# A change to a kernel

A Trainium2 kernel in Tile. Each change is traced through the code before it is run; then its result is given, and at the end why.

## The inputs

From the reference program:

~~~python
D_MODEL = 1024
BATCH = 1
SEQ = 1024
DEPTH = 2
DEC_BATCH = 8
DEC_SEQ = 4
PAST_LEN = 8192
PAGE_SIZE = 128
N_A_LAYERS = DEPTH // 2
N_B_LAYERS = DEPTH - N_A_LAYERS
GROUP_SIZE = 16
N_GROUPS = D_MODEL // GROUP_SIZE
STATE_N = 64
HEAD_DIM = 64
N_HEADS = D_MODEL // HEAD_DIM
N_KV_HEADS = 4
Q_PER_KV = N_HEADS // N_KV_HEADS
WINDOW = 128
D_FF = 4 * D_MODEL
EPS = 1e-6
DT_MIN = 1e-3
DT_MAX = 1e-1
F32 = jnp.float32
kernel_name = "yoco_s5_swa_sink_decoder_step"
_drawn_inputs = setup_inputs
def setup_inputs(seed: int = 0) -> dict:
    key = jax.random.key(seed)
    ks = jax.random.split(key, 32)
    def nrm(k, shape, scale):
        return jax.random.normal(k, shape, F32) * scale
    n_idx = jnp.arange(STATE_N, dtype=F32)
    a_shape = (N_A_LAYERS, N_GROUPS, STATE_N)
    return {
        "x_prompt": nrm(ks[0], (BATCH, SEQ, D_MODEL), 1.0),
        "x_sample": nrm(ks[1], (DEC_BATCH, DEC_SEQ, D_MODEL), 1.0),
        "state_ssm_re": nrm(ks[2], (N_A_LAYERS, DEC_BATCH, N_GROUPS, STATE_N), 0.5),
        "state_ssm_im": nrm(ks[3], (N_A_LAYERS, DEC_BATCH, N_GROUPS, STATE_N), 0.5),
        "cache_k": nrm(ks[4], (DEC_BATCH, WINDOW, N_KV_HEADS, HEAD_DIM), 1.0),
        "cache_v": nrm(ks[5], (DEC_BATCH, WINDOW, N_KV_HEADS, HEAD_DIM), 1.0),
        "norm_mix": 1.0 + nrm(ks[6], (DEPTH, D_MODEL), 0.02),
        "norm_ffn": 1.0 + nrm(ks[7], (DEPTH, D_MODEL), 0.02),
        "ssm_a_re": -0.5 + nrm(ks[8], a_shape, 0.01),
        "ssm_a_im": math.pi * n_idx + nrm(ks[9], a_shape, 0.01),
        "ssm_log_dt": jax.random.uniform(ks[10], (N_A_LAYERS, N_GROUPS), F32,
                                         minval=math.log(DT_MIN), maxval=math.log(DT_MAX)),
        "ssm_b_re": nrm(ks[11], (N_A_LAYERS, N_GROUPS, STATE_N, GROUP_SIZE), (2 * GROUP_SIZE) ** -0.5),
        "ssm_b_im": nrm(ks[12], (N_A_LAYERS, N_GROUPS, STATE_N, GROUP_SIZE), (2 * GROUP_SIZE) ** -0.5),
        "ssm_c_re": nrm(ks[13], (N_A_LAYERS, N_GROUPS, GROUP_SIZE, STATE_N), (2 * STATE_N) ** -0.5),
        "ssm_c_im": nrm(ks[14], (N_A_LAYERS, N_GROUPS, GROUP_SIZE, STATE_N), (2 * STATE_N) ** -0.5),
        "ssm_d": nrm(ks[15], (N_A_LAYERS, D_MODEL), 0.5),
        "ssm_w_glu": nrm(ks[16], (N_A_LAYERS, D_MODEL, 2 * D_MODEL), D_MODEL ** -0.5),
        "kv_norm": 1.0 + nrm(ks[17], (D_MODEL,), 0.02),
        "w_kv": nrm(ks[18], (D_MODEL, 2 * N_KV_HEADS * HEAD_DIM), D_MODEL ** -0.5),
        "k_norm": 1.0 + nrm(ks[19], (HEAD_DIM,), 0.02),
        "w_q": nrm(ks[20], (N_B_LAYERS, D_MODEL, N_HEADS * HEAD_DIM), D_MODEL ** -0.5),
        "q_norm": 1.0 + nrm(ks[21], (N_B_LAYERS, HEAD_DIM), 0.02),
        "attn_sinks": nrm(ks[22], (N_B_LAYERS, N_HEADS), 0.5),
        "w_o": nrm(ks[23], (N_B_LAYERS, N_HEADS * HEAD_DIM, D_MODEL), (N_HEADS * HEAD_DIM) ** -0.5),
        "w_up": nrm(ks[24], (DEPTH, D_MODEL, D_FF), D_MODEL ** -0.5),
        "w_down": nrm(ks[25], (DEPTH, D_FF, D_MODEL), D_FF ** -0.5),
    }
def setup_inputs(seed=0):
    import zlib
    import numpy as np
    out = dict(_drawn_inputs(seed))
    spreads = {}
    factors = {'ssm_a_re': 14.255, 'kv_norm': 2.865, 'k_norm': 2.827, 'q_norm': 8.0, 'attn_sinks': 8.0}
    for name, (base, spread) in spreads.items():
        noise = np.random.default_rng([zlib.crc32(name.encode()), seed]).standard_normal(out[name].shape)
        drawn = base * np.exp(spread * noise) if base else spread * noise
        out[name] = __import__('jax').numpy.asarray(drawn.astype(out[name].dtype))
    for name, factor in factors.items():
        out[name] = (out[name] * factor).astype(out[name].dtype)
    return out
~~~

## The kernel

This version passes the check below. Parts that the changes do not touch are left out, as marked.

~~~python
import math
from contextlib import ExitStack
import numpy as np
from concourse import mybir
import concourse.bass as bass
F=mybir.dt.float32; R=mybir.dt.float32r; I32=mybir.dt.int32
AF=mybir.ActivationFunctionType; OP=mybir.AluOpType
P=128; D=1024; NT=1056; NB=352; NH=528; KT=8; DFF=4096; EPS=1e-6
G=64; LC=8; NCH=128
SLOT=2176
TOK=[128*j for j in range(8)]+[NT-P]
NEG=-1e30
# ... lines 13 to 39 left out
    return dict(cst=c,nd=nd,ns=ns,sel=sel)
class Core:
    def __init__(self, ctx, tc, I, consts):
# ... lines 43 to 59 left out
        self.ex=g.tile([P,1216],F,name="ex"); self.ex2=g.tile([P,256],F,name="ex2")
# ... lines 61 to 70 left out
        self.rtok=self.sm(9)
        self.wi=0; self.wfree=None
    def psum(self, **tags):
        self.pools.close()
        self.pp={t:self.pools.enter_context(self.tc.tile_pool(name="ps_"+t,bufs=n,space=bass.MemoryType.PSUM,reuse_waits="tile")) for t,n in tags.items()}
# ... lines 76 to 79 left out
    def slot(self, i, dt=F, shape=(P,SLOT)):
        return self.g.tile(list(shape),dt,name=f"S{i}",tag=f"S{i}")
    def wt(self, i, dt=F, shape=(P,1024)):
        return self.g.tile(list(shape),dt,name=f"W{i}",tag=f"W{i}")
# ... lines 84 to 87 left out
        self.rbc=self.rt[:,0:NT]; self.tqa=self.rt[:,NT:2464]
# ... lines 89 to 91 left out
    def load(self, i, ap, kt, m):
        t=self.wt(i,F,(P,kt,m))
        self.nc.sync.dma_start(t,ap)
        return t
    def split(self, i, raw, gam=None, eng=None):
        nc=self.nc; kt,m=raw.shape[1],raw.shape[2]
        hi=self.wt(3+i,R,(P,kt,m)); lo=self.wt(6+i,R,(P,kt,m))
# ... lines 99 to 107 left out
    def prep(self, jobs):
        raws={}; ws={}; wid={}; lru=[0,1,2]
        at={}
        for i,j in enumerate(jobs):
            if j.get('w') is None: continue
            c=j.get('wid',lru[0]); lru.remove(c); lru.append(c); wid[i]=c
            at.setdefault(i-j.get('la',3),[]).append((0,i))
            at.setdefault(i-j.get('sa',2),[]).append((1,i))
        def loads(k):
            for o,i in at.get(k,[]):
                if o==0: raws[i]=self.load(wid[i],*jobs[i]['w'])
        def splits(k):
            for o,i in at.get(k,[]):
                if o==1: ws[i]=self.split(wid[i],raws.pop(i),jobs[i].get('gam'),jobs[i].get('eng'))
        return jobs,ws,loads,splits
    def run(self, st):
        jobs,ws,loads,splits=st
        prev=None
        for i,j in enumerate(jobs):
            loads(i)
            if 'pre' in j: j['pre']()
            if prev is not None: prev()
            if 'mid' in j: j['mid']()
            splits(i)
            prev=j['mm'](ws.pop(i,None))
        if prev is not None: prev()
    def acc_tile(self):
        return [self.bank("acc") for _ in range(3)]
    late=()
    def mm_tile(self, ps, hi, lo, c0, X, start=True, stop=True, mid=None, kts=None, K=None):
        nc=self.nc; K=K or len(X)
        for k in (kts if kts is not None else range(K)):
            if self.late and k: self.late.pop(0)()
            if len(self.late)>4: self.late.pop(0)()
            if mid is not None: mid(k)
            x=X[k]
            for part,w in ((0,hi),(1,hi),(0,lo)):
                wk=w[:,k,c0:c0+P]
                for nb in range(3):
                    nc.tensor.matmul(ps[nb][:,:NB],wk,x[:,part,nb*NB:(nb+1)*NB],
                        start=start and k==0 and part==0 and w is hi, stop=stop and k==K-1 and w is lo)
    def mm_last(self, ps, hi, lo, c0, X):
        for nb in range(3):
            for k,x in enumerate(X):
                if self.late and k: self.late.pop(0)()
                for part,w in ((0,hi),(1,hi),(0,lo)):
                    self.nc.tensor.matmul(ps[nb][:,:NB],w[:,k,c0:c0+P],x[:,part,nb*NB:(nb+1)*NB],start=k==0 and part==0 and w is hi,stop=k==len(X)-1 and w is lo)
    def nb(self,ap,i): return ap[:,i*NB:(i+1)*NB]
# ... lines 156 to 161 left out
    def xpart(self, x, t, gam, p, eng=None):
        nc=self.nc
        if gam is None:
            if p==0: nc.scalar.copy(t[:,0,:],x)
            else: (eng or nc.vector).tensor_tensor(t[:,1,:],x,t[:,0,:].bitcast(F),op=OP.subtract)
        else:
            if p==0: nc.scalar.mul(t[:,0,:],x,gam)
            else: nc.vector.scalar_tensor_tensor(t[:,1,:],x,gam,t[:,0,:].bitcast(F),op0=OP.mult,op1=OP.subtract)
    def xsq(self, x, first, tmp=None):
        nc=self.nc; tmp=self.sqx if tmp is None else tmp
        if first: nc.scalar.square(self.acc,x)
        else:
            nc.scalar.square(tmp,x)
            nc.vector.tensor_tensor(self.acc,self.acc,tmp,op=OP.add)
    def rms_tok(self):
        nc=self.nc
        ps=self.bank()
        for j in range(9):
            nc.tensor.matmul(ps[:,j:j+1],self.acc[:,TOK[j]:TOK[j]+P],self.ones,start=True,stop=True)
        r=self.rtok
        nc.vector.tensor_scalar(r,ps[:,:9],1.0/D,EPS,op0=OP.mult,op1=OP.add)
        nc.gpsimd.tensor_tensor(r,r,self.mhalf[:,:9],op=OP.pow)
        return r
    def bcast_tok(self, r, dst):
        nc=self.nc
        for j0,n in ((0,4),(4,4),(8,1)):
            ps=self.bank()
            for j in range(j0,j0+n):
                nc.tensor.transpose(ps[:,(j-j0)*P:(j-j0+1)*P],r[:,j:j+1].to_broadcast([P,P]),self.ident)
            if n>1: nc.scalar.copy(dst[:,j0*P:(j0+n)*P],ps)
            else: nc.scalar.copy(dst[:,1024:1056],ps[:,96:128])
    def mlp(self, w_up, w_down, X, H, final, first_mid=None):
        nc=self.nc; jobs=[]; kr=3 if first_mid else 1
        hs={}; first=[]
        free=list(H)
        def up(i):
            def mm(w):
                ps=self.acc_tile()
                def mid(k):
                    if i==0 and first_mid: first_mid(k)
                    if i==1 and k==kr: self.rms_tok()
                    if i==1 and k==kr+3: self.bcast_tok(self.rtok,self.rbc)
                self.mm_tile(ps,w[0],w[1],0,X,mid=mid)
                def evac():
                    c=free.pop(0); s=self.hl(c); hs[i]=(c,s)
                    for nb in range(3):
                        sl=slice(nb*NB,(nb+1)*NB)
                        t=self.tmp(); q=self.tmp()
                        nc.vector.scalar_tensor_tensor(t,ps[nb][:,:NB],0.0,self.rbc[:,sl],op0=OP.max,op1=OP.mult)
                        nc.scalar.square(s[:,0,sl],t)
                        nc.gpsimd.tensor_tensor(q,t,t,op=OP.mult)
                        nc.vector.tensor_tensor(s[:,1,sl],q,s[:,0,sl].bitcast(F),op=OP.subtract)
                if i==0:
                    first.append(evac); return None
                if i==1: first.pop()()
                return evac
            return dict(w=(w_up[:,i*P:(i+1)*P].rearrange("(k p) m -> p k m",p=P),8,P),mm=mm)
        def down(e,mp):
            def mm(w):
                Hs=[hs[4*e+k][1] for k in range(4)]
                pss=[self.acc_tile(),self.acc_tile()]
                def ev(j):
                    m=2*mp+j
                    for nb in range(3):
                        xn=self.nb(self.x[m],nb)
                        nc.vector.tensor_tensor(xn,xn,pss[j][nb][:,:NB],op=OP.add)
                    if e==7: final(m)
                if e==7 and mp==0:
                    for j in range(2): self.mm_tile(pss[j],w[0],w[1],j*P,Hs,kts=range(3))
                    for j in range(2): self.mm_tile(pss[j],w[0],w[1],j*P,Hs,kts=range(3,4))
                    ev(0)
                else:
                    self.mm_tile(pss[0],w[0],w[1],0,Hs)
                    ev(0)
                    (self.mm_last if e==7 and mp==3 else self.mm_tile)(pss[1],w[0],w[1],P,Hs)
                if mp==3:
                    for k in range(4): free.append(hs.pop(4*e+k)[0])
                return lambda: ev(1)
            return dict(w=(w_down[e*512:(e+1)*512,mp*256:(mp+1)*256].rearrange("(k p) m -> p k m",p=P),4,256),mm=mm)
        for e in range(8):
            for i in range(4*e+(1 if e else 0),min(4*e+5,32)): jobs.append(up(i))
            for mp in range(4): jobs.append(down(e,mp))
        return jobs
    def s_ops(self, gam, xd):
        nc=self.nc; V=nc.vector; A=nc.scalar; mult,add,sub=OP.mult,OP.add,OP.subtract
        op=[{} for _ in range(4)]; Z=lambda:None
        lo=lambda m: self.x[m][:,0:NH]; up=lambda m: self.x[m][:,NH:NT]
        d=self.ex[:,0:NH]; g1=self.ex[:,NH:2*NH]
# ... lines 250 to 302 stand in the diff
        EV=(7,9,0,2); OD=(1,3,5,4)
        def load(p):
# ... lines 305 to 315 stand in the diff
            if n=='1': src=a11
            if n=='2': src=a12
            if n=='4': src=a22
            if n=='5': src=Z.s[0]
            if n=='6': src=Z.s[1]; V.tensor_tensor(src,a11,Z.s[0],op=OP.subtract)
            if n=='7': src=Z.s[2]; V.tensor_tensor(src,a21,a11,op=OP.subtract)
            if n=='3': src=Z.s[3]; V.tensor_tensor(src,a12,Z.s[1],op=OP.add)
            A.copy(w[:,0],src)
            V.tensor_tensor(w[:,1],src,w[:,0].bitcast(F),op=OP.subtract)
            sets[p,n]=w
        def prod(p,n,js,bank,start,stop,mid=None):
            w=sets[p,n]
            for j in js:
                if mid: mid(j)
                o=op[j][n]
                for part,q in ((0,0),(1,0),(0,1)):
                    for h in range(2):
                        T.matmul(bank[:,h,0:264],w[:,q,j,:],o[:,part,264*h:264*h+264],start=start and j==js[0] and part==0 and q==0,stop=stop and j==js[-1] and q==1,skip_group_check=True)
        v2=lambda ap: ap.rearrange("p (h n) -> p h n",h=2)
        ns=[0,0]
        def tot(a,bank):
            s=self.tqa[:,NH*(ns[0]%2):NH*(ns[0]%2)+NH]; ns[0]+=1
            V.tensor_tensor(v2(s),v2(a),bank[:,:,0:264],op=OP.add); return s
        def emit(s,p,i,h):
            V.scalar_tensor_tensor(s,s,0.0,self.rbc[:,NH*h:NH*h+NH],op0=OP.max,op1=OP.mult)
# ... lines 341 to 346 stand in the diff
            def slot(n):
                def mm(_):
                    if n=='1':
                        b['A']=self.pp["A"].tile([P,2,512],F,name="b_A",tag="b_A")
                        prod(p,'1',range(4),b['A'],True,True)
                        return lambda: A.copy(v2(c1),b['A'][:,:,0:264])
                    if n=='2':
                        prod(p,'2',range(4),q('2'),True,True)
                        return lambda: emit(tot(c1,b['2']),p,0,0)
                    if n=='2a': prod(p,'2',range(3),q('2'),True,True)
                    if n=='2b':
# ... lines 358 to 403 stand in the diff
            return [dict(mm=slot(n),mid=mid(i)) for i,n in enumerate(ORD)]
        hs={}
        def hload(e):
            hs[e]=[self.hl(i) for i in (OD if e%2 else EV)]
            for k in range(4): nc.sync.dma_start(hs[e][k][:,1,:].bitcast(F),hd[4*e+k])
        def xload(m):
            self.x[m]=self.g.tile([P,NT],F,name=f"x{m}",tag=f"x{m}"); nc.sync.dma_start(self.x[m],xd[m])
        def hsplit(e,k):
            t=hs[e][k]; r=t[:,1,:].bitcast(F)
            A.copy(t[:,0,:],r); V.tensor_tensor(t[:,1,:],r,t[:,0,:].bitcast(F),op=OP.subtract)
# ... lines 414 to 419 stand in the diff
                        xn=self.nb(self.x[m],nb)
                        V.tensor_tensor(xn,xn,pss[j][nb][:,:NB],op=OP.add)
                    if e==7: final(m)
                self.mm_tile(pss[0],w[0],w[1],0,hs[e])
                ev(0)
                (self.mm_last if e==7 and mp==3 else self.mm_tile)(pss[1],w[0],w[1],P,hs[e])
# ... lines 426 to 441 stand in the diff
        S=self.Ss=[self.slot(i) for i in range(13)]; W=[self.wt(i) for i in range(9)]; X=self.x; ident=self.ident
        mult,add,sub=OP.mult,OP.add,OP.subtract
        x_t=[s[:,0:2048].rearrange("p (r d) -> p r d",r=2) for s in S[9:13]]
        def pc(t,a,n): return t[:,a:a+n]
        v3=lambda ap,g: ap.rearrange("p (g n) -> p g n",g=g)
        E_=[pc(S[i],0,1024).rearrange("p (c g k) -> p c g k",c=2,g=4) for i in (0,1)]
        U_=[v3(pc(S[i],1024,1152),8) for i in (0,1)]
        PT_=[v3(pc(S[i],0,1024),8) for i in (2,3)]
# ... lines 450 to 454 left out
        zs=v3(pc(S[7],1024,512),4)
# ... lines 456 to 467 left out
        ex=self.ex
        ap9=pc(ex,0,576).rearrange("p (c g t) -> p c g t",c=2,g=32)
        Shi=pc(ex,576,512).rearrange("p (c b g) -> p c b g",c=2,b=8)
        Hf=pc(ex,1088,64).rearrange("p (c g) -> p c g",c=2)
        rho8=pc(ex,1152,32); rp=pc(ex,1184,8); Dg=pc(ex,1192,8); ssq=pc(ex,1200,9)
# ... lines 473 to 527 left out
        are=pc(pr,0,32); aim=pc(pr,32,32); ldt=pc(pr,64,32); dt=pc(pr,96,32)
# ... lines 529 to 533 left out
        pg=self.bank()
        T.matmul(pg,self.selg,g2,start=True,stop=True)
        MAG=12582912.0
        def vexp(dst,src,n,t):
            k=t[:,0:n]; r=t[:,n:2*n]; q=t[:,2*n:3*n]; kf=t[:,3*n:4*n]; ki=kf.bitcast(I32)
            cf=[1/5040.,1/720.,1/120.,1/24.,1/6.,0.5,1.0]
            stt=V.scalar_tensor_tensor; ts=V.tensor_scalar
            return [lambda: ts(r,src,88.0,-87.0,op0=OP.min,op1=OP.max),
                lambda: ts(k,r,1.4426950408889634,MAG,op0=mult,op1=add),
                lambda: ts(k,k,MAG,None,op0=sub),
                lambda: stt(r,k,-0.693359375,r,op0=mult,op1=add),
                lambda: stt(r,k,2.12194440e-4,r,op0=mult,op1=add),
                lambda: ts(k,k,127.0,None,op0=add),
                lambda: ts(q,r,cf[0],None,op0=mult),
                lambda: V.tensor_copy(ki,k)]+[lambda c=c: stt(q,q,c,r,op0=add,op1=mult) for c in cf[1:2]]+[
                lambda: ts(ki,ki,23,None,op0=OP.logical_shift_left)]+[lambda c=c: stt(q,q,c,r,op0=add,op1=mult) for c in cf[2:]]+[
                lambda: stt(dst,q,1.0,kf,op0=add,op1=mult)]
# ... lines 551 to 556 left out
        ts,stt=V.tensor_scalar,V.scalar_tensor_tensor
        w1,w2,w3,w4,nr=[pc(pr,576+32*i,32) for i in range(5)]
        A1=[lambda: ts(th[:,1,:],th[:,0,:],8.0,None,op0=mult),
# ... lines 560 to 563 left out
            lambda: ts(kk,kk,MAG,None,op0=sub)]
        A1+=[lambda c=c,src=src: stt(rr,kk,-c,src,op0=mult,op1=add) for c,src in ((c1,thf),(c2,rr),(c3,rr))]
        A1+=[lambda: ts(rr,rr,3.1415925,-3.1415925,op0=OP.min,op1=OP.max),
            lambda: stt(ra,rr,-1.0,rr,op0=mult,op1=OP.max),
# ... lines 568 to 577 left out
        A.activation(pc(W[6],256,256),ra,AF.Sin,scale=-1.0,bias=self.halfpi)
# ... lines 579 to 599 left out
        for c,src in ((0,cn),(1,sn)):
            PL.tensor_copy(B16[:,c,:,1],src[:,1,:]); PL.tensor_copy(A8[:,c,:,1],src[:,5,:])
        pt=[pt0,pt1]
        for lo,j in ((2,2),(4,3),(8,4)): grow(PL,B16,lo,lo,sd(j),pt)
# ... lines 604 to 606 left out
        V.tensor_tensor(w3,ab[1],aim,op=mult)
        V.tensor_tensor(w2,nr,are,op=mult)
        V.tensor_tensor(w4,ab[1],are,op=mult)
        V.tensor_tensor(nr,nr,aim,op=mult)
        V.tensor_tensor(w2,w2,w3,op=add)
        V.tensor_tensor(w4,w4,nr,op=sub)
# ... lines 613 to 620 left out
        for lo,n,s in ((2,1,1),(3,2,2),(5,4,4)):
# ... lines 622 to 678 left out
        def s1_e(ft,eng=PL,t=None):
            gs=gsl(ft); t=[a[:,0:448].rearrange("p (g t e) -> p g t e",g=4,t=7) for a in t or pt]
            E=E_[ft%2]
# ... lines 682 to 684 left out
        def s1_q(ft):
# ... lines 686 to 692 left out
            t0,t1=[sp[ft-1][:,c,:].rearrange("p (g t e) -> p g t e",g=4,t=8) for c in range(2)]
# ... lines 694 to 750 left out
        def s2_rot(ft,part):
            E=E_[ft%2]; Er,Ei=E[:,0],E[:,1]; tt=V.tensor_tensor
            t0,t1=[t[:,0:512].rearrange("p (g k) -> p g k",g=4) for t in (dt0,dt1)]
            s=sp[ft]; Sr,Si=[s[:,c].rearrange("p (g k) -> p g k",g=4) for c in range(2)]
            if part:
# ... lines 756 to 762 left out
                tt(Hr,Hr,Sr,op=sub); tt(Hi,Hi,Si,op=add)
                return
            tt(t0,Si,Ei,op=mult); tt(t1,Sr,Ei,op=mult)
            tt(Sr,Sr,Er,op=mult); tt(Si,Si,Er,op=mult)
            tt(Sr,Sr,t0,op=add); tt(Si,Si,t1,op=sub)
# ... lines 768 to 770 left out
        def s3_y(ft,mid):
            A.copy(Hf[:,:,gsl(ft)],H_[:,:,:,136])
            Tt=T_[ft%2]; U=U_[ft%2]; Q=Q_[ft%2]
            for b in range(2):
                if b: mid()
# ... lines 776 to 785 left out
        def s3_zt(ft):
# ... lines 787 to 794 left out
            A.copy(zs[0:8].rearrange("p t (g c) -> p g t c",g=8),pb[0:8,:].rearrange("p (g t c) -> p g t c",g=8,t=4))
        def s3_zT(ft):
# ... lines 797 to 802 left out
            for t in range(4):
                T.transpose(pb[:,(3-t)*8:(3-t)*8+8],zs[0:8,t,:],ident[0:8,0:8])
            A.copy(X[ft][:,1024:1056],pb[:,0:32])
        ok=lambda i: 0<=i<8
        zl=self.zs=[]
        def split_z(n,eng=None):
            for k in range(len(zl),n): zl.append(self.xsplit(X[k],self.ZO[k],eng=eng))
        self.psum(aux=3,s=2,c=1)
        s1_e(0); s1_p0(); s1_u(0); xs_row(0); s1_U(0); s1_PT(0); s1_q(0); s1_p(1); xs_row(1)
        for i in range(-1,7):
# ... lines 813 to 815 left out
            K=lambda: s1_K(i+1) if ok(i+1) else None
            if ok(i): s3_y(i,K)
            else: K()
# ... lines 819 to 827 left out
        self.psum(aux=5,acc=3); self.new_rt()
# ... lines 829 to 858 left out
    def glu(self, w, final, tail, rest, states, last):
        nc=self.nc; I=self.I
        def first(wt):
            ps=self.g0=self.acc_tile(); done=[0]
            def go(n):
                self.mm_tile(ps,wt()[0],wt()[1],0,self.zs,kts=range(done[0],n),K=8); done[0]=n
            return go
        self.glu_first=first
        xs=self.ex[0:32,0:1024]
# ... lines 868 to 874 left out
                for i in range(4):
                    r=4*h+i
                    nc.tensor.transpose(pb[:,i*P:i*P+P],x_t[r//2][:,r%2,c],self.ident)
                nc.scalar.copy(self.x[m][:,0:1024].rearrange("p (k t) -> p t k",t=8)[:,4*h:4*h+4,:],pb.rearrange("p (t k) -> p t k",t=4))
                return
            pb=self.bank()
            nc.tensor.transpose(pb[:,0:32],xs[:,c],self.ident[:32,:32])
            nc.scalar.copy(self.x[m][:,1024:1056],pb[:,0:32])
# ... lines 883 to 896 stand in the diff
                    else:
                        for nb in range(3):
                            t=self.tmp(); xn=self.nb(self.x[m],nb)
                            nc.vector.tensor_tensor(t,ps[nb][:,:NB],self.nb(self.rbc,nb),op=OP.mult)
                            nc.vector.tensor_tensor(xn,xn,t,op=OP.add)
                        final(m)
                return evac
            c0=(D if gate else 0)+m*P
            d=dict(w=(w[:,c0:c0+P].rearrange("(k p) m -> p k m",p=P),8,P),mm=mm)
# ... lines 906 to 912 stand in the diff
        nc=self.nc; I=self.I; V=nc.vector; A=nc.scalar; T=nc.tensor; PL=nc.gpsimd
        gkv=self.gcol[:,24:32]; gq=self.gcol[:,32:40]
        self.kf=[self.acc,self.sqx]
        self.q=[None]*8; self.vw=self.ex2
        t18=self.sm(18); s18=self.sm(18)
        rb=self.rtok.unsqueeze(2).to_broadcast([P,9,2])
        pend=[]
        def norm(dst,g,sq):
# ... lines 921 to 933 left out
            def bc(i):
# ... lines 935 to 938 left out
                if n>1: d=dst()[:,j0*P:(j0+n)*P]; s=pb
                else: d=dst()[:,1024:1056]; s=pb[:,96:128]
                V.scalar_tensor_tensor(d,d,g,s,op0=OP.mult,op1=OP.mult)
            return [lambda: A.square(sq(),dst()),ms,spread]+[lambda i=i: bc(i) for i in range(3)]
        nrm=[]
        sc={}
        def norm_row(dst,g):
            if not sc:
                t=self.slot(qs[3],R)
                sc['hi']=t[:,0:NT]; sc['lo']=t[:,NT:2*NT]; sc['b']=self.g.tile([P,592],R,name="exb",tag="exb")[:,0:P]
                A.copy(sc['b'].rearrange("p (h n) -> p h n",h=2),self.bones.unsqueeze(2).to_broadcast([P,2,64]))
            e=self.ex
            rs=[e[:,64:416],e[:,768:1120]]; us=[e[:,416:768],self.tq[3],self.tq[2]]
            def lo(i):
                V.tensor_tensor(self.nb(sc['lo'],i),self.tq[i],self.nb(sc['hi'],i).bitcast(F),op=OP.subtract)
            def sq():
                for i in range(3):
                    d=self.nb(dst(),i)
                    A.square(self.nb(sc['hi'],i),d); PL.tensor_tensor(self.tq[i],d,d,op=OP.mult)
                for i in range(3): lo(i)
            pbs=[None]*3
            def a(i):
                pb=pbs[i]=self.bank()[:,:NB]; r=rs[i%2]; u=us[i]
                T.matmul(pb,sc['b'],self.nb(sc['hi'],i),start=True,stop=False)
                T.matmul(pb,sc['b'],self.nb(sc['lo'],i),start=False,stop=True)
# ... lines 964 to 971 left out
            def c(i):
                d=self.nb(dst(),i); V.scalar_tensor_tensor(d,d,g,us[i],op0=OP.mult,op1=OP.mult)
# ... lines 974 to 980 left out
        def tile(dst,g,w,gam,kt=None,old=False,last=False):
            def mm(wt):
                ps=self.acc_tile()
                def mid(k):
                    if kt==1:
                        if k==1: self.rms_tok()
                        if k==4: self.bcast_tok(self.rtok,self.rbc)
                    if k>3 and nrm: nrm.pop(0)()
                    if last and self.early and k: self.early.pop(0)()
                self.mm_tile(ps,wt[0],wt[1],0,X,mid=mid)
                def evac_n():
                    rest=nrm[:] if kt is None else []
                    if rest: nrm.clear()
                    for nb in range(3): V.tensor_tensor(self.nb(dst(),nb),ps[nb][:,:NB],self.nb(self.rbc,nb),op=OP.mult)
                    for f in rest: f()
                    nrm.extend(norm_row(dst,g))
                    if kt!=1: nrm.pop(0)()
                def evac():
                    while nrm: nrm.pop(0)()
                    for nb in range(3): A.copy(self.nb(dst(),nb),ps[nb][:,:NB])
                    pend.extend(norm(dst,g,(lambda: self.sq7) if last else (lambda: self.tqa[:,0:NT])))
                if kt==0: A.preload_act_table_set('natural_log_exp_and_others'); k0.append(evac_n); return None
                if kt==1: k0.pop()()
                return evac if old else evac_n
            return dict(w=(w.rearrange("(k p) m -> p k m",p=P),8,P),mm=mm,gam=gam)
        vps=[]
        def vjob(h):
            def mm(wt):
                vps.append(wt)
                if h==0: return None
                ob=[]
                self.v=self.slot(vs)[:,0:2048].rearrange("p (b d) -> p b d",b=8)
                def ev(j):
                    o=ob[j//2][:,(j%2)*256:(j%2)*256+256]
                    A.mul(self.v[:,j,:] if j<8 else self.vw,o,self.rtok[:,j:j+1])
                for j in range(9):
                    if j%2==0: ob.append(self.bank("acc"))
                    o=ob[-1][:,(j%2)*256:(j%2)*256+256]
                    for k in range(8):
                        x=X[k]; hi,lo=vps[k//4]
                        xh=x[:,0,TOK[j]:TOK[j]+P]; xl=x[:,1,TOK[j]:TOK[j]+P]
                        T.matmul(o,xh,hi[:,k%4,:],start=k==0,stop=False)
                        T.matmul(o,xh,lo[:,k%4,:],start=False,stop=False)
                        T.matmul(o,xl,hi[:,k%4,:],start=False,stop=k==7)
# ... lines 1025 to 1032 left out
            return dict(w=(I['w_kv'][512*h:512*h+512,256:512].rearrange("(k p) m -> p k m",p=P),4,256),mm=mm,gam=gkv[:,4*h:4*h+4])
        def q(m):
            if self.q[m] is None:
                t=self.slot(qs[m//2])
                self.q[m]=t[:,0:NT]; self.q[m+1]=t[:,NT:2*NT]
            return self.q[m]
        jobs=[tile(lambda t=t: self.kf[t],self.gqk[:,1:2],I['w_kv'][:,128*t:128*t+128],gkv,kt=t) for t in range(2)]
        jobs+=[vjob(0),vjob(1)]
        nv=len(jobs)+1
        jobs+=[tile(lambda m=m: q(m),self.gqk[:,0:1],I['w_q'][0][:,128*m:128*m+128],gq,old=m>5,last=m==7) for m in range(8)]
        jobs[nv]['sa']=1
        return jobs
    def attn(self, X, out, final):
        nc=self.nc; I=self.I; V=nc.vector; A=nc.scalar; T=nc.tensor; PL=nc.gpsimd
        mult,add,sub=OP.mult,OP.add,OP.subtract
        ident=self.ident; dma=nc.sync.dma_start
        Z=lambda:None
        CH=((0,2),(2,4),(4,6),(6,8))
        def setup():
            f32=lambda ap: ap.bitcast(F)
            Z.ex=self.g.tile([P,592],F,name="exb",tag="exb"); Z.nd=Z.ex[:,0:256]
# ... lines 1054 to 1074 left out
        st=[[self.sm(4) for _ in range(4)] for _ in range(2)]
# ... lines 1076 to 1088 left out
        live={}
# ... lines 1090 to 1129 left out
        def split_o(s):
            v,b=divmod(s,8)
            if Z.oh is None: Z.oh=self.g.tile([P,2,2,2,288],R,name="oh",tag="rt")
# ... lines 1133 to 1139 left out
        def oproj(v,c,m):
            n=256 if c<3 else 288
            pb=self.bank("acc"); o=Z.oh[:,c%2,:,:,:n]
            hi,lo=wts[v,m//4]; c0=(m%4)*P
# ... lines 1144 to 1192 left out
        def s_trans(v):
            S=Z.Ss; pb=self.bank("acc")
# ... lines 1195 to 1199 left out
        def s_pv(v):
            pb=self.bank("acc")
# ... lines 1202 to 1208 left out
        def outk():
            pb=self.bank("acc"); o=Z.ok
# ... lines 1211 to 1217 left out
        def early(i):
# ... lines 1219 to 1221 left out
            if i==4: scores(0,"acc"); soft(0)
            if i in (3,5): self.pend.pop(0)()
        self.early=[lambda i=i: early(i) for i in range(7)]
        def start():
# ... lines 1226 to 1228 left out
            self.scb=self.slot(X[2])[:,0:1152].rearrange("p (j n) -> p j n",j=9)
# ... lines 1230 to 1233 left out
        def w_load(v):
            for h in range(2):
                raws[h]=self.load(h,I['w_o'][0][256*v:256*v+256,512*h:512*h+512].rearrange("(k p) m -> p k m",p=P),2,512)
        def outs(n,last=False):
            for i in range(min(n,len(todo))):
                v,c,m=todo.pop(0)
                pend.append((c,m,oproj(v,c,m),m%4==1 and not last))
# ... lines 1241 to 1289 left out
        def ajob(i):
            def mm(w):
                if i==0:
                    self.psum(sc=2,pt=2,pv=1,acc=3); self.auxtag="acc"
# ... lines 1294 to 1296 left out
            return dict(mm=mm)
        def tail(w):
# ... lines 1299 to 1304 left out
            self.auxtag="aux"; self.new_rt()
            return None
        return [ajob(i) for i in range(8)]+[dict(mm=tail)]
    def y_out(self, slots, y_p, y_s):
        nc=self.nc; self.late=[]; n=[0]; bufs=[]
        yp=y_p[0].rearrange("(b p) d -> p b d",p=P); ys=y_s.rearrange("b q d -> q b d")
        def part(m,i):
            c=slice(m*P,m*P+P)
            def go():
                if not bufs: bufs.extend(self.slot(k) for k in slots)
# ... lines 1315 to 1322 left out
                    nc.scalar.copy(o[0:32,0:P],pb[0:32,0:P])
                    for q in range(4): nc.sync.dma_start(ys[3-q][:,c],o[8*q:8*q+8,0:P])
            return go
        def final(m):
            self.late.extend(part(m,i) for i in range(3))
        return final
def yoco_kernel(tc, I, C, out):
    with ExitStack() as ctx:
        c=Core(ctx,tc,I,C)
# ... lines 1332 to 1338 stand in the diff
            X1[m]=c.xsplit(c.x[m],XS[m]); c.xsq(c.x[m],m==0)
        up,f=c.mlp_s(I['w_up'][0],I['w_down'][0],so,xd,x1); jobs+=up; last.update(f)
        jobs+=c.kvq(X1,H[:4],H[4],out)
        XS2=H[:4]+[XS[i] for i in (0,1,2,5)]; H2=[H[4]]+[XS[i] for i in (3,4,6,7)]
        X2=[None]*8
        def x2(m,a,b,p):
            if X2[m] is None: X2[m]=c.hl(XS2[m])
            c.xpart(c.x[m][:,a:b],X2[m][:,:,a:b],g[:,40+m:41+m],p)
        jobs+=c.attn(XS,out,x2)
        def sq(m): c.xsq(c.x[m],m==0,c.rbc if m%2 else c.sqx)
        up=c.mlp(I['w_up'][1],I['w_down'][1],X2,H2,c.y_out(XS2[:4],out['y_p'],out['y_s']),sq)
        up[0].update(wid=2,la=2,sa=1,pre=lambda: c.psum(aux=2,acc=6),eng=c.nc.gpsimd); up[1].update(wid=0,sa=1); up[2].update(wid=1)
        st.append(c.prep(jobs+up))
        def early():
            _,ws,loads,splits=st[0]
# ... lines 1354 to 1358 left out
        st.append(c.ssm([out['re_p'],out['im_p']],[out['re_s'],out['im_s']],early))
        c.run(st[0])
        while c.late: c.late.pop(0)()
_INS=['x_prompt','x_sample','state_ssm_re','state_ssm_im','cache_k','cache_v','norm_mix','norm_ffn','ssm_a_re','ssm_a_im','ssm_log_dt',
      'ssm_b_re','ssm_b_im','ssm_c_re','ssm_c_im','ssm_d','ssm_w_glu','kv_norm','w_kv','k_norm','w_q','q_norm','attn_sinks','w_o','w_up','w_down']
_OUTS=[('y_p',(1,1024,1024)),('y_s',(8,4,1024)),('re_p',(1,1,64,64)),('im_p',(1,1,64,64)),('k_p',(1,128,4,64)),('v_p',(1,128,4,64)),
       ('re_s',(1,8,64,64)),('im_s',(1,8,64,64)),('k_s',(8,128,4,64)),('v_s',(8,128,4,64))]
def kernel(**inputs):
# ... lines 1367 to 1370 left out
    arrays,I,C,out={},{},{},{}
    for name in _INS:
        a=np.ascontiguousarray(inputs[name])
        arrays[f"in_{name}_dram"]=a
        I[name]=nc.dram_tensor(f"in_{name}_dram",a.shape,mybir.dt.from_np(a.dtype),kind="ExternalInput").ap()
# ... lines 1376 to 1384 left out
~~~

## The check

Each version is built for the chip and then run in the instruction-level simulator with its race detector on. The run must end, and the outputs must be finite and agree with the reference within bounds. A version can fail by a data race, a semaphore race, a deadlock, NaN or inf, wrong values, a read of memory that it has not written, or a refusal by the build. The simulator fills memory that was never written with NaN and refuses most reads of bytes that still belong to an earlier tile. Tile gives a tile its slot at its first write; tiles of one tag take their slots in the order in which the code first writes them, while other ready work may be reordered; a deadlock over slots is found when the kernel is built.

## Change 1, to the kernel above

~~~diff
--- before.py
+++ after.py
@@ -250,53 +250,52 @@
         def two(i):
             t=self.slot(i,R); return [t[:,1088*u:1088*u+NT].rearrange("p (a n) -> p a n",a=2) for u in range(2)]
         def xt(m): return self.g.tile([P,2,NH],R,name=f"xo{m}",tag=f"x{m}")
-        def put(j,n,dst,src,g=None):
+        def hi(j,n,dst,src,g=None):
             op[j][n]=dst
-            if g is None:
-                A.copy(dst[:,0],src); V.tensor_tensor(dst[:,1],src,dst[:,0].bitcast(F),op=sub)
-            else:
-                A.mul(dst[:,0],src,g); V.scalar_tensor_tensor(dst[:,1],src,g,dst[:,0].bitcast(F),op0=mult,op1=sub)
+            if g is None: A.copy(dst[:,0],src)
+            else: A.mul(dst[:,0],src,g)
+            def low():
+                if g is None: V.tensor_tensor(dst[:,1],src,dst[:,0].bitcast(F),op=sub)
+                else: V.scalar_tensor_tensor(dst[:,1],src,g,dst[:,0].bitcast(F),op0=mult,op1=sub)
+            return low
         ga=lambda j: gam[:,2*j:2*j+1]; gb=lambda j: gam[:,2*j+1:2*j+2]
-        def t1(j,dst):
-            V.tensor_tensor(d,up(2*j),lo(2*j),op=sub); put(j,'5',dst,d,ga(j))
-        def t2(j,dst):
-            A.mul(g1,up(2*j+1),gb(j))
-            V.scalar_tensor_tensor(Z.e,d,ga(j),g1,op0=mult,op1=sub); put(j,'6',dst,Z.e)
-        def t3(j,dst):
-            V.scalar_tensor_tensor(g1,up(2*j),ga(j),g1,op0=mult,op1=sub); put(j,'7',dst,g1)
-        def t4(j,dst=None):
-            V.scalar_tensor_tensor(Z.e,lo(2*j+1),gb(j),Z.e,op0=mult,op1=add)
-            if dst is not None: put(j,'4',dst,Z.e)
-        b11=lambda j,dst: put(j,'1',dst,lo(2*j),ga(j))
-        b21=lambda j,dst: put(j,'2',dst,lo(2*j+1),gb(j))
-        b22=lambda j,dst: put(j,'3',dst,up(2*j+1),gb(j))
+        stt=V.scalar_tensor_tensor
+        def diff(j): V.tensor_tensor(d,up(2*j),lo(2*j),op=sub)
+        def gx(j): A.mul(g1,up(2*j+1),gb(j))
+        def s2(j): stt(Z.e,d,ga(j),g1,op0=mult,op1=sub)
+        def s4(j): stt(d,lo(2*j+1),gb(j),Z.e,op0=mult,op1=add)
+        def s3(j): stt(Z.e,up(2*j),ga(j),g1,op0=mult,op1=sub)
+        def own(j):
+            l=[hi(j,'3',xt(2*j+1),g1),hi(j,'4',xt(2*j),d)]
+            for f in l: f()
+        def full(j,t12,b,t3):
+            diff(j); l5=hi(j,'5',t12[1],d,ga(j)); gx(j); l1=hi(j,'1',b[0],lo(2*j),ga(j))
+            s2(j); l5(); l6=hi(j,'6',t12[0],Z.e); l2=hi(j,'2',b[1],lo(2*j+1),gb(j))
+            l1(); s4(j); l6(); l2(); s3(j); l7=hi(j,'7',t3,Z.e); own(j); l7()
         def ready(m):
             self.xsq(self.x[m],m==0)
             nc.sync.dma_start(xd[m],self.x[m])
             if m==1:
                 Z.e=self.g.tile([P,592],F,name="exb",tag="exb")[:,0:NH]
-                a=two(7); t1(0,a[1]); t2(0,a[0]); a=two(11); t3(0,a[0]); t4(0,a[1])
-                a=two(10); b11(0,a[0]); b21(0,a[1]); Z.h=two(12); b22(0,Z.h[0])
-            if m==3:
-                a=two(9); t1(1,a[1]); t2(1,a[0]); t3(1,Z.h[1]); t4(1)
-                b11(1,xt(0)); b21(1,xt(1))
+                Z.h=two(12); full(0,two(10),two(7),Z.h[0])
+            if m==3: full(1,two(11),two(9),Z.h[1])
         def free(k):
+            if k==0:
+                t=two(8); diff(2); l5=hi(2,'5',t[1],d,ga(2)); gx(2); s2(2); l5(); l6=hi(2,'6',t[0],Z.e); s4(2); l6(); s3(2)
             if k==1:
-                a=two(8); put(1,'4',a[0],Z.e); b22(1,a[1])
-            if k==2: a=two(0); t1(2,a[1]); t2(2,a[0])
-            if k==3: b11(2,xt(2)); b21(2,xt(3))
-            if k==4: a=two(1); t3(2,a[0]); t4(2,a[1])
-            if k==5: Z.h=two(3); b22(2,Z.h[0])
-            if k==6: Z.b=two(2); t1(3,Z.b[1]); b11(3,xt(4))
+                t=two(0); l=[hi(2,'1',t[0],lo(4),ga(2)),hi(2,'2',t[1],lo(5),gb(2))]
+                for f in l: f()
+                own(2)
+            if k==2: Z.b=two(2); hi(3,'1',Z.b[0],lo(6),ga(3))()
+            if k==3: Z.h=two(1); hi(2,'7',Z.h[0],Z.e)()
+            if k==4: Z.t=two(3); diff(3); hi(3,'5',Z.t[1],d,ga(3))()
         def late(n):
-            if n==0: b21(3,xt(5)); t2(3,Z.b[0])
-            if n==1: t3(3,Z.h[1])
-            if n==2: Z.c=two(5); t4(3,Z.c[0])
-            if n==3: b22(3,Z.c[1])
-        return op,ready,free,late
+            if n==0: l2=hi(3,'2',Z.b[1],lo(7),gb(3)); gx(3); s2(3); l6=hi(3,'6',Z.t[0],Z.e); l2(); s4(3); l6()
+            if n==1: s3(3); own(3); hi(3,'7',Z.h[1],Z.e)()
+        return op,ready,free,late,Z
     def mlp_s(self, w_up, w_down, sops, xd, final):
         nc=self.nc; V=nc.vector; A=nc.scalar; T=nc.tensor; jobs=[]; Z=lambda:None
-        op,ready,free,late=sops
+        op,ready,free,late=sops[:4]
         hd=self.dp.tile([32,P,NT],F,name="hd")
         wv=w_up.rearrange("(j a k) m -> a k j m",a=2,k=P)
         raw={}; sets={}; S={}
@@ -305,11 +304,11 @@
             ts=[self.wt(0,F,(P,4,256)),self.wt(2,F,(P,4,256))] if p%2==0 else [self.wt(1,F,(P,4,256)),Z.E[0].rearrange("p (j m) -> p j m",j=4)]
             for a in range(2): nc.sync.dma_start(ts[a],wv[a][:,:,256*p:256*p+256])
             raw[p]=ts
-        TAG=(3,6,5,8,4,7)
+        TAG=(3,6,None,5,8,4,7)
         ORD0='1256473'; ORD='1265743'
         def prep(p,n):
             r1,r2=raw[p]; i=(ORD if p else ORD0).index(n)
-            w=self.wt(TAG[i],R,(P,2,4,P)) if i<6 else Z.w6
+            w=self.wt(TAG[i],R,(P,2,4,P)) if i!=2 else Z.w6
             a11,a21,a12,a22=r1[:,:,0:P],r1[:,:,P:256],r2[:,:,0:P],r2[:,:,P:256]
             if n in '56' and (p,1) not in S:
                 S[p,1]=Z.s[0]; V.tensor_tensor(Z.s[0],a21,a22,op=OP.add)
@@ -341,6 +340,14 @@
             q=Z.st[ns[1]%4]; ns[1]+=1
             A.square(q,s); nc.sync.dma_start(hd[2*p+i][:,NH*h:NH*h+NH],q)
         c1,u2,u3=self.sqx[:,0:NH],self.sqx[:,NH:NT],self.ex[:,0:NH]
+        def room(k):
+            if k==5: t=self.slot(5); Z.E=[t[:,0:1024],t[:,1088:2112]]
+            if k==6: Z.w6=self.slot(4,R)[:,0:1024].rearrange("p (a j m) -> p a j m",a=2,j=4)
+            if k==7:
+                t=self.slot(6); Z.E+=[t[:,0:1024]]
+                Z.st=[t[:,1088+NH*i:1088+NH*i+NH] for i in range(2)]+[self.ex[:,NH:2*NH],sops[4].e]
+            if k in (5,7): Z.s=[e[:,512*i:512*i+512].rearrange("p (j m) -> p j m",j=4) for e in Z.E[1:3] for i in range(2)]
+            if k==6: prep(0,'5')
         def pair(p):
             b={}
             def q(n): b[n]=self.pp["q"].tile([P,2,512],F,name="b_q",tag="b_q"); return b[n]
@@ -358,46 +365,39 @@
                         prod(p,'2',(3,),b['2'],False,True)
                         def f(): b['s']=tot(c1,b['2'])
                         return f
-                    if n=='5': prod(p,'5',range(4),q('5'),True,True,(lambda j: self.rms_tok() if j==2 else None) if p==0 else None)
+                    if n=='5': prod(p,'5',range(4),q('5'),True,True,(lambda j: self.rms_tok() if j==0 else None) if p==0 else None)
+                    if n=='4a': prod(p,'4',(0,1),q('4'),True,True)
+                    if n=='4b':
+                        prod(p,'4',(2,3),b['4'],False,True)
+                        def f():
+                            emit(b['s'],p,0,0); emit(b['s2'],p,1,1); emit(tot(u3,b['4']),p,1,0)
+                        return f
                     if n=='4':
                         prod(p,'4',range(4),q('4'),True,True)
-                        if p: return lambda: emit(tot(u3,b['4']),p,1,0)
+                        return lambda: emit(tot(u3,b['4']),p,1,0)
                     if n=='6':
-                        prod(p,'6',range(4),b['A'],False,True,(lambda j: self.bcast_tok(self.rtok,self.rbc) if j==2 else None) if p==0 else None)
-                        def f():
-                            A.copy(v2(u2),b['A'][:,:,0:264])
-                            if p==0: emit(b['s'],p,0,0)
-                        return f
+                        prod(p,'6',range(4),b['A'],False,True)
+                        return lambda: A.copy(v2(u2),b['A'][:,:,0:264])
                     if n=='7':
-                        prod(p,'7',range(4),b['A'],False,True)
+                        prod(p,'7',range(4),b['A'],False,True,(lambda j: self.bcast_tok(self.rtok,self.rbc) if j==2 else None) if p==0 else None)
                         def f():
                             A.copy(v2(u3),b['A'][:,:,0:264])
-                            s=tot(u3,b['5'])
-                            emit(s,p,1,1)
-                            if p==0: emit(tot(u3,b['4']),p,1,0)
+                            b['s2']=tot(u3,b['5'])
+                            if p: emit(b['s2'],p,1,1)
                         return f
                     if n=='3':
                         prod(p,'3',range(4),b['5'],False,True)
                         return lambda: emit(tot(u2,b['5']),p,0,1)
                 return mm
             if p==0:
-                def m0():
-                    self.psum(aux=2,A=1,q=2)
-                    t=self.slot(4); Z.E=[t[:,0:1024],t[:,1088:2112]]
-                    t=self.slot(6); Z.E+=[t[:,0:1024]]; Z.st=[t[:,1088+NH*i:1088+NH*i+NH] for i in range(2)]
-                    Z.s=[e[:,512*i:512*i+512].rearrange("p (j m) -> p j m",j=4) for e in Z.E[1:3] for i in range(2)]
-                    prep(0,'5'); late(0); load(1)
-                def m4():
-                    Z.w6=self.g.tile([P,2,4,P],R,name="w6",tag="x6")
-                    t=self.g.tile([P,2,NH],F,name="hst",tag="x7"); Z.st+=[t[:,0],t[:,1]]
-                    prep(0,'3')
-                mids=[m0,lambda: (prep(0,'6'),late(1)),lambda: (late(2),prep(0,'4')),lambda: (prep(0,'7'),late(3)),m4,None,
-                    lambda: prep(1,'1'),lambda: prep(1,'2')]
-                return [dict(mm=slot(n),**({'mid':f} if f else {})) for n,f in zip(('1','2a','5','2b','6','4','7','3'),mids)]
+                mids=[lambda: (self.psum(aux=2,q=2,A=1),late(0),load(1)),lambda: prep(0,'6'),None,lambda: prep(0,'4'),lambda: late(1),
+                    lambda: prep(0,'7'),lambda: prep(0,'3'),lambda: prep(1,'1'),lambda: prep(1,'2')]
+                return [dict(mm=slot(n),**({'mid':f} if f else {})) for n,f in zip(('1','2a','5','2b','6','4a','7','4b','3'),mids)]
             def mid(i):
                 def f():
                     if i==1 and p<15: load(p+1)
-                    if i==4 and p==15: hload(0); xload(0); xload(1)
+                    if i==2 and p==15: hload(0)
+                    if i>4 and p==15: hsplit(0,2*i-10); hsplit(0,2*i-9)
                     if i<5: prep(p,ORD[i+2])
                     elif p<15: prep(p+1,ORD[i-5])
                 return f
@@ -414,6 +414,7 @@
         def down(e,mp):
             def mm(w):
                 pss=[self.acc_tile(),self.acc_tile()]
+                if e==0 and mp==0: pss.reverse()
                 def ev(j):
                     m=2*mp+j
                     for nb in range(3):
@@ -426,16 +427,17 @@
                 return lambda: ev(1)
             def mid():
                 if e==0 and mp==0:
-                    hsplit(0,0); self.psum(aux=2,acc=6)
-                    for k in range(1,4): hsplit(0,k)
-                if e==0 and mp<3: xload(2*mp+2); xload(2*mp+3)
-                if mp==0 and e<7: hload(e+1)
+                    self.psum(aux=2,acc=6)
+                    for m in range(8): xload(m)
+                if mp==(e==0) and e<7: hload(e+1)
                 if mp>1 and e<7: hsplit(e+1,2*mp-4); hsplit(e+1,2*mp-3)
-            return dict(w=(w_down[e*512:(e+1)*512,mp*256:(mp+1)*256].rearrange("(k p) m -> p k m",p=P),4,256),mm=mm,mid=mid)
+            d=dict(w=(w_down[e*512:(e+1)*512,mp*256:(mp+1)*256].rearrange("(k p) m -> p k m",p=P),4,256),mm=mm,mid=mid)
+            if e==0 and mp<3: d['la'],d['sa']=((7,3),(7,1),(3,1))[mp]
+            return d
         for p in range(16): jobs+=pair(p)
         for e in range(8):
             for mp in range(4): jobs.append(down(e,mp))
-        return jobs,dict(load=lambda: load(0),prep=lambda: (prep(0,'1'),prep(0,'2')))
+        return jobs,dict(load=lambda: load(0),prep=lambda: (prep(0,'1'),prep(0,'2')),free=lambda k: (free(k),room(k)))
     def ssm(self, out_p, out_s, early):
         nc=self.nc; I=self.I; V=nc.vector; A=nc.scalar; PL=nc.gpsimd; T=nc.tensor
         self.psum(aux=8)
@@ -883,14 +885,24 @@
         def job(i):
             m=i//2; gate=i%2==0
             def mm(wt):
-                ps=self.acc_tile() if i else self.g0
+                if i==15: pg=self.acc_tile()
+                ps=self.g0 if i==0 else self.acc_tile() if i!=14 else None
                 def mid(k):
                     if i==0 and k==4: rest()
                     if i==0 and k==6: states()
-                    if i==15: last['free'](k)
                     if i in(1,3):
                         for u in range(3*k//2,3*(k+1)//2): resid(4*(i//3)+u//3,u%3)
-                self.mm_tile(ps,wt[0],wt[1],0,self.zs,mid=mid,kts=None if i else range(3,8),K=8)
+                if i==14: last['w']=wt; return None
+                if i==15:
+                    wg=last['w']
+                    for k in range(9):
+                        if k<8: self.mm_tile(pg,wg[0],wg[1],0,self.zs,kts=(k,),K=8)
+                        if k==7:
+                            for nb in range(3): nc.scalar.activation(self.nb(self.rbc,nb),pg[nb][:,:NB],AF.Sigmoid)
+                        if k:
+                            self.mm_tile(ps,wt[0],wt[1],0,self.zs,kts=(k-1,),K=8)
+                            last['free'](k-1)
+                else: self.mm_tile(ps,wt[0],wt[1],0,self.zs,mid=mid,kts=None if i else range(3,8),K=8)
                 def evac():
                     if gate:
                         for nb in range(3): nc.scalar.activation(self.nb(self.rbc,nb),ps[nb][:,:NB],AF.Sigmoid)
@@ -906,7 +918,7 @@
             if i==0: d.update(pre=pre,wid=1,eng=nc.gpsimd)
             if i==1: d['mid']=lambda: self.psum(aux=2,acc=6)
             if i==13: d['pre']=lambda: last['load']()
-            if i==14: d['mid']=lambda: last['prep']()
+            if i==15: d['mid']=lambda: last['prep']()
             return d
         return [job(i) for i in range(16)]
     def kvq(self, X, qs, vs, out):
@@ -1332,7 +1344,7 @@
         g=c.gcol; st=[]
         XS=[7,9,10,11,12,8,0,2]; H=[1,3,5,4,6]
         xd=c.dp.tile([8,P,NT],F,name="xd")
-        so=c.s_ops(g[:,16:24],xd); last=dict(free=so[2])
+        so=c.s_ops(g[:,16:24],xd); last={}
         jobs=c.glu(I['ssm_w_glu'][0],so[1],None,lambda: st[1][0](),lambda: st[1][1](),last)
         X1=[None]*8
         def x1(m):
~~~

### Trace

1. Diff, in order.
   - `s_ops`: `put` becomes `hi` plus a deferred `low`. The formulas move among `d` = `ex[:,0:528]`, `g1` = `ex[:,528:1056]` and `Z.e` (tag exb). Operand slots are redistributed.
   - `TAG`: index 2 is now `Z.w6`, in slot 4 instead of tag x6.
   - `room(k)` takes slots 5, 4 and 6. `Z.st` gains `g1` and `Z.e`.
   - Pair 0 has nine slots, with product 4 split into `4a` and `4b`, and `rms_tok`/`bcast_tok` moved.
   - Pair 15 loads and splits `hs[0]` early. Down job 0 reverses `pss` and reloads all x. The first three down jobs get new `la`/`sa`.
   - GLU job 14 only saves its weights. Job 15 does both products. `last` starts empty.

2. Formulas. `full(j)`: `diff` gives d = up−lo, `gx` gives g1 = b22, and `s2` gives Z.e = ga·d−g1. `l5()` reads d before `s4` overwrites it. `l6()` reads Z.e before `s3` overwrites it. Operand 3 is now `g1`, which `s3` no longer destroys. Operand 4 is `d` = gb·lo+Z.e, and operand 7 is Z.e = ga·up−g1. All match the old values to fp32 rounding.

3. Does `own(j)` take tag x{m} while x[m] is still to be read? In `full`, the last x reads are `l1`, `l2`, `s4` and `s3`, all before `own`. For j=2, `free(0)` runs diff/gx/s2/s4/s3, and `free(1)` reads lo(4) and lo(5), then calls `own(2)`. For j=3, `late(0)` reads lo(7) and up(7), and `late(1)` runs `s3(3); own(3)`. No x read follows in any of the three.

4. Shared scratch between j=2 and j=3. `free(3)` splits operand 7 from Z.e. `free(4)` overwrites d after `own(2)` read it. `late(0)` rewrites g1 and Z.e after their readers. x[6] is final when job 13's evac runs at job 14. x[7] is final in job 15's evac, which `prev()` calls before `late(0)`.

5. Job 14/15 weights. Job 0 has wid 1, so the ids run 1,0,2 repeating: job 13 has 0, job 14 has 2, job 15 has 1. Job 14's halves are W5 and W8, job 15's W4 and W7. `load(0)` at job 13 fills W0 and W2, whose raws were split at jobs 11 and 12. `prep(0,'1')` and `prep(0,'2')` at job 15 take W3 and W6, last read by job 13. W5 is first rewritten by `prep(0,'6')` in pair slot index 1, after job 15. The saved weights survive.

6. Job 15 PSUM: `pg` takes three banks and `ps` three, with acc=6. For k=0 `pg` starts. At k=7 it stops and the three Sigmoids write `rbc`. At k=8 `ps` finishes with kts=(7,). The groups sit in different banks, so neither start clears the other's bits, as the Trainium skill's PSUM page describes for the zero region. Job 13's evac read `rbc` before job 14, and job 15's evac reads it after the Sigmoids.

7. Slots of `zs`. `free(k-1)` now runs after both products have read zs[k-1]. The slots taken are 8,0,2,1,3,5,4,6. The list `ZO` is left out. If slot 2 were a later z tile, could the wait close a cycle? The writers are ScalarE, VectorE and sync. Job 15's matmuls need only existing weights and z tiles, not those writers, so it would be a stall.

8. `room`: at k=5 `Z.E[1:3]` has one entry, so `Z.s` has two views. `prep(0,'5')` at k=6 needs only `Z.s[0]` and `Z.w6`, both set. At k=7 there are four. `load(1)` uses `Z.E[0]`, set at k=5. Slot 6 reaches column 2144 of 2176. `sops[4].e` was set at `ready(1)`.

9. Pair 0: slots 1,2a,5,2b,6,4a,7,4b,3.
   - Preps: 6 at mid 1, 4 at mid 3, 7 at mid 5, 3 at mid 6, each before its product.
   - Operands of j=3: 1 and 5 from `free`, 2 and 6 from `late(0)`, 3, 4 and 7 from `late(1)` at index 4. First use of 4 at j=3 is `4b`, index 7.
   - The q pool has two tiles: `4a` reuses bank pair 2, read by the `2b` evac at index 4. `b['5']` is read alone by the evac of 7 before product 3 adds to it.
   - PSUM: 2+4+2 = 8 banks.

10. Could pair 0's `b['s']` be overwritten? The totals go to tqa halves 0 (2b) and 1 (s2). The `4b` evac emits both before the third total reuses half 0. `bcast_tok` runs at index 6 and all emits come from index 8 on, so `rbc` is right. `u3` overwrites d only after `late(1)`. The staging views g1 and Z.e are written later still.

11. `Z.w6`, middle trip: p=1 mid 0 writes product 6's weights; pair 0's product 5 read it at index 2. W5, W8, W4 and W7 are rewritten at mids 1 to 4, after pair 0 finished. Pair p reads each before pair p+1 rewrites it.

12. Last trip, D = first down job.
   - Down 0 loads W0 at D−7 (pair 14's raw is finished) and splits into W3/W6 at D−3, after products 1 and 2.
   - Down 1 loads W2 at D−6 and splits into W5/W8 at D, after products 5 and 7.
   - Down 2 loads W1 at D−1; `prep(15,'7')` was the last to read it, at D−5. It splits into W4/W7 at D+1.
   - Down 3 loads W0 at D, after the split at D−3.

13. `hload(0)` at p=15, i=2 takes slots 7,9,0,2. Those hold exactly operands 1 and 2 for j=0..3, finished at indices 0 and 1. `hsplit` covers k=0,1 at i=5 and k=2,3 at i=6. hd rows 0–3 came from pairs 0 and 1.

14. Down 0: all `xload`s follow product 3 of pair 15, the last reader of the xo tiles. `mp==(e==0)` gives mp 1 for e=0 and mp 0 otherwise, before the splits at mp 2 and 3. `hload(1)` takes slots 1,3,5,4, whose operands, raws and w6 are all finished. `pss.reverse()` only exchanges two sets of three tiles. The exb tag is next written in kvq, after the last emit.

15. Weighing: no fault was found. The riskiest new access is staging in `g1` and `Z.e`. It is closed by `own(3); hi(3,'7',Z.h[1],Z.e)()` at index 4, ahead of the first emit at index 8. The unseen `ZO` order leaves a small doubt, more about time than values. The forecast is a pass.

Verdict before the run: it passes the check (chance of passing: 86 in 100).

### Result

The version passed the check. It also gave the right result on a Trainium2 chip.

## Why change 1 passed

A near version deadlocked:

~~~text
DeadlockException: Deadlock detected!
Tile S6_3802 (needed by I-4021, InstActivation from kernel.py::341) is waiting for a slot of tag 'S6' (without tag= or offset=, a tile's tag is its name) of pool 'g' (bufs=1); all of that tag's slots are held by S6_3781.
If the tiles on a line above must be live at the same time, raise bufs= for their tag or give some of them another tag.
  line 1393, in kernel: with _tile.TileContext(nc) as tc:
~~~

From that version to this one:

~~~diff
--- before.py
+++ after.py
@@ -391,5 +391,5 @@
                 return mm
             if p==0:
-                mids=[lambda: (self.psum(aux=2,q=2,A=1),room(7),late(0),load(1)),lambda: prep(0,'6'),None,lambda: prep(0,'4'),lambda: late(1),
+                mids=[lambda: (self.psum(aux=2,q=2,A=1),late(0),load(1)),lambda: prep(0,'6'),None,lambda: prep(0,'4'),lambda: late(1),
                     lambda: prep(0,'7'),lambda: prep(0,'3'),lambda: prep(1,'1'),lambda: prep(1,'2')]
                 return [dict(mm=slot(n),**({'mid':f} if f else {})) for n,f in zip(('1','2a','5','2b','6','4a','7','4b','3'),mids)]
~~~

The near version broke at slot 6. `room(7)` takes `t=self.slot(6)` and cuts both scratch sets from that one tile: `Z.E+=[t[:,0:1024]]`, whose views become `Z.s[2]` and `Z.s[3]`, and the first two entries of `Z.st`. It already runs once in GLU job 15, because `last['free'](k-1)` reaches 7 and the entry is `free=lambda k: (free(k),room(k))`.

The near version calls `room(7)` again in pair 0's first mid. `Z.st` then points into a second S6 tile. The second `Z.E+=` only appends a fourth entry, so `Z.E[1:3]` and the rebuilt `Z.s` keep the first tile.

The message fits. S6_3802 is needed by an InstActivation at line 341; by the hunk's numbering that is `A.square(q,s)`, its first write through `Z.st`. S6_3781 still holds the only slot. By the printed code its users are the `prep` writes and reads of `Z.s[2]` and `Z.s[3]`, which continue in every later pair, after the first `emit`.

The mid printed here has no `room(7)`, so one S6 tile serves both. The rule is in the message (bufs=1) and in the stated slot allocation at first write. The near version produced no program; this one was also right on the chip.

The trace in hindsight. The forecast was right. Step 8 comes nearest to the deciding point: it shows `room(7)` run at k=7, four `Z.s` views, and slot 6 used to column 2144 of 2176. It does not ask whether `room(7)` is called again, so the single S6 tile behind `Z.s` and `Z.st` is not named as the risk; step 15 names the staging in `g1` and `Z.e` instead. Step 7 rests on the left-out `ZO` list and calls a conflict there a stall without the order being printed. The pass settles that doubt for the build and simulator, and the chip run gave the right result.

To carry over. When a change moves a tile's allocation into a helper called by index, count every call that reaches it. With bufs=1, a second call deadlocks if any saved view still uses the first tile after the new one is first written and that use has to wait for the new tile's write or for work behind it.
